# A change to a kernel

A Trainium2 kernel in raw Bass. Each change is traced through the code before it is run; then its result is given, and at the end why.

## The inputs

From the reference program:

~~~python
D_MODEL = 1024
BATCH = 1
SEQ = 256
DEPTH = 2
DEC_BATCH = 8
DEC_SEQ = 4
PAST_LEN = 2048
PAGE_SIZE = 128
D_MIX = D_MODEL
GROUP_W = D_MIX // 4
H_A = 4
HD_A = GROUP_W // H_A
CONV_W = 4
LRU_C = 8.0
H_B = 4
DK_B = GROUP_W // H_B
DV_B = GROUP_W // H_B
H_C = 4
DK_C = GROUP_W // H_C
DV_C = GROUP_W // H_C
H_D = 4
DK_D = GROUP_W // H_D
DV_D = GROUP_W // H_D
CHUNK = 64
ROPE_BASE = 10000.0
D_FF = 2816
N_EXPERTS = 8
TOP_K = 2
D_FF_EXPERT = 1408
N_DENSE = (DEPTH + 1) // 2
N_MOE = DEPTH // 2
ALPHA = (2.0 * DEPTH) ** 0.25
BETA = (8.0 * DEPTH) ** -0.25
LN_EPS = 1e-5
HEAD_EPS = 1e-6
NEG_BIG = -1e30
LB_FLOOR = 1e-30
PROJ_SIZES = (GROUP_W, GROUP_W,
              H_B * DK_B, H_B * DK_B, H_B * DV_B, H_B * DV_B, H_B, H_B,
              H_C * DK_C, H_C * DK_C, H_C * DV_C, H_C * DV_C,
              H_D * DK_D, H_D * DK_D, H_D * DV_D, H_D * DV_D)
D_IN = sum(PROJ_SIZES)
kernel_name = 'hybrid_rglru_mlstm_retnet_hgrn2_decode_step'
~~~

The reference program's inputs, by name, type and shape:

~~~text
x_prompt: float32 [1, 256, 1024]
x_sample: float32 [8, 4, 1024]
state_rglru_h: float32 [2, 8, 256]
state_rglru_conv: float32 [2, 8, 3, 256]
state_mlstm_C: float32 [2, 8, 4, 64, 64]
state_mlstm_n: float32 [2, 8, 4, 64]
state_mlstm_m: float32 [2, 8, 4]
state_ret_S: float32 [2, 8, 4, 64, 64]
state_hgrn_S: float32 [2, 8, 4, 64, 64]
w_in: float32 [2, 1024, 3592]
w_out: float32 [2, 1024, 1024]
ln_mix_g: float32 [2, 1024]
ln_mix_b: float32 [2, 1024]
ln_ffn_g: float32 [2, 1024]
ln_ffn_b: float32 [2, 1024]
conv_w: float32 [2, 4, 256]
conv_b: float32 [2, 256]
lru_wr: float32 [2, 4, 64, 64]
lru_br: float32 [2, 256]
lru_wi: float32 [2, 4, 64, 64]
lru_bi: float32 [2, 256]
lru_lambda: float32 [2, 256]
mlstm_bi: float32 [2, 4]
mlstm_bf: float32 [2, 4]
mlstm_norm_g: float32 [2, 256]
ret_norm_g: float32 [2, 256]
hgrn_lb: float32 [2, 256]
hgrn_norm_g: float32 [2, 256]
ffn_w1: float32 [1, 1024, 2816]
ffn_w3: float32 [1, 1024, 2816]
ffn_w2: float32 [1, 2816, 1024]
moe_router: float32 [1, 1024, 8]
moe_router_b: float32 [1, 8]
moe_w1: float32 [1, 8, 1024, 1408]
moe_w3: float32 [1, 8, 1024, 1408]
moe_w2: float32 [1, 8, 1408, 1024]
~~~

## The kernel

This version passes the check below. Parts that the changes do not touch are left out, as marked.

~~~python
from contextlib import ExitStack
import numpy as np
import concourse.bass as bass
from concourse import mybir
F32 = mybir.dt.float32
U32 = mybir.dt.uint32
ALU = mybir.AluOpType
ACT = mybir.ActivationFunctionType
AX_X = mybir.AxisListType.X
P = 128
D, KT = 1024, 8
SEQ, NB, DSEQ = 256, 8, 4
NS = NB * DSEQ
T = SEQ + NS
DEPTH, GW, NH, HD = 2, 256, 4, 64
PAST = 2048
D_FF, NE, D_FE = 2816, 8, 1408
GATE_COL = 2 * GW + 4 * GW
NPT = 28
XA, GA, QB, KB, VB, OB, QC, KC, VC, GC, QD, FD, ID, GD = range(0, NPT, 2)
ALPHA = (2.0 * DEPTH) ** 0.25
LN_EPS, HEAD_EPS = 1e-5, 1e-6
VAR_FLOOR = 1e-37
TINY = 2.0 ** -60
WP = 3 + SEQ + NB * (3 + DSEQ)
WC = WP - 3
SC = 3 + SEQ
WS = SEQ + P + NS
LEVELS = (64, 32, 16, 8, 4, 2, 1)
NEG = -1e30
ORDER = (FD, QD, KB, QB, XA, VB, KC, QC, ID, VC, GA, GD, GC, OB)
# ... lines 32 to 38 stand in the diff
SEVEN_GROUPS = ((0, 2), (2, 5), (5, 7))
OUT_PE, OUT_DV = "p1 p5 p6 p2 p7 p3".split(), "s1 s5 u2 u3 low".split()
CAP, NG, GT = 96, 3, 32
HALVES = slice(0, P), slice(P, T)
TH = T // 2
TOKEN_HALVES = slice(0, TH), slice(TH, T)
LN_HALVES = TOKEN_HALVES, HALVES, HALVES[::-1]
ROWS_ORDER = (1, 0, 2)
NUP, KH, KD = 11, KT // 2, 11
HALF_OUT, HALF_DOWN = 6, 5
NCH = 4
CH, CO = D_FE // NCH, D // NCH
FT = D_FE // P
UP_SLOTS = [((0, 1), (6, 7), (2, 3))[n % 3] if n < 8 else ((0, 1), (6, 7))[n % 2] for n in range(NUP)]
DOWN_SLOTS = ((2, 3, 4), (8, 9, 10))
U1_BANKS = [(0, 1, 2), (6, 7, 3)] + [(0, 1, 2) if e % 2 == 0 else (3, 4, 5) for e in range(2, NE)]
W1_AT = (0, 1, 9, 10, 11, 12, 13, 14)
W3_AT = (2, 3, 4, 15, 5, 6, 7, 8)
STORES = 3 * 2 + 2
HR = P // NH
VEC = {}
for _name, _rows in (("ln_mix_g", 16), ("ln_mix_b", 16), ("ln_ffn_g", 16), ("ln_ffn_b", 16), ("conv_w", 16),
                     ("conv_b", 4), ("lru_br", 4), ("lru_bi", 4), ("lru_lambda", 4), ("mlstm_norm_g", 4),
                     ("ret_norm_g", 4), ("hgrn_norm_g", 4), ("hgrn_lb", 4)):
    VEC[_name] = (sum(r for _, r in VEC.values()), _rows)
NVEC = sum(r for _, r in VEC.values())
COLS = {}
for _name, _n in (("vectors", NVEC), ("state_cols", 160), ("gate_bias", 2 * DEPTH), ("m0", DEPTH * NB),
                  ("router", KT * HR), ("router_bias", NE)):
    COLS[_name] = (sum(n for _, n in COLS.values()), _n)
NCOL = sum(n for _, n in COLS.values())
SEMAPHORES = """
early_tables_in tables_in columns_in x_in_0 x_in_1 first_panel_in spin_ready gate_weights_in levels_zeroed lru_in s0_in prep prep_exp
in_ps in_ev sx_in_0 sx_in_1 sx_t sx_w sx_pe sx_ac sx_dv swap_k_in swap_q_in out_ps out_x up_ps ffn_h down_ps down_x x_ready mixed vm_ready states_stored
w_sums dw_sums x_sums h_sums ffn_pe ffn_dv ffn_ac
gate_ps gate_dv gate_ac lru_ps lru_dv lru_ac hg_ps hg_dv hg_ac ret_ps ret_dv ret_ac ml_ps ml_dv ml_ac
th_ac
x_sum ln_mean_ps ln_sq ln_fold ln_var_ps ln_xc ln_sd ln_xn z_xc dve_chain
y_stored lgp_ps lgp_done logits_ps first_xe xtk_ps xtk_done flag_ready lg_ready xg_zeroed small_zeroed sel_done pos_ps count_ps places_done oh_ready oh_ps
idx_ready gate_exp x_sent xgt_in_0 xgt_in_1 xe_done d_x d_x_ps u1_step u3_step u3_last ht_done dn_step
moe_s moe_h y_ev y_last y_sent gh_ready gh_ps gt_ready comb_ps base_ready sample_in z_total zs_ps glo_in_0 glo_in_1 glo_in_2 ln_room dl_step ghi_in_0 ghi_in_1 ghi_in_2 ln_rows_in z_sq z_sd y_rows gate_row d_up
d_dn d_ye d_gate_ps
""".split()
STEPS = {
    "gate_ps": "gates gif mcol mb",
    "gate_dv": "gsb lif abs rows mcol",
# ... lines 85 to 115 left out
def shape_tables():
    parts, where, at = [], {}, 0
    def put(name, a):
        nonlocal at
        a = np.asarray(a, np.float32)
        full = np.zeros((P,) + a.shape[1:], np.float32)
        full[:a.shape[0]] = a
        flat = full.reshape(P, -1)
# ... lines 124 to 132 left out
    put("lnmean", np.full((P, P), 1.0 / D))
# ... lines 134 to 178 left out
def decoder_kernel(nc, A, out, tab, where):
    with ExitStack() as ctx:
        def sb(name, shape):
            return ctx.enter_context(nc.sbuf_tensor(name, shape, F32))
        S = {n: ctx.enter_context(nc.semaphore(n)) for n in SEMAPHORES}
        def mark(name, step, l):
            return S[name], len(STEPS[name]) * l + STEPS[name].index(step) + 1
# ... lines 186 to 201 left out
        def ev(tile, l):
            panel = ORDER.index(tile - tile % 2)
            if panel in SEVEN:
                return seven_out(l, SEVEN.index(panel), 1)
            return S["in_ev"], N_IN * l + dense(2 * panel + tile % 2) + 1
# ... lines 207 to 214 left out
        def done(ins, name, step, l):
            issued[name] += 1
            assert issued[name] == mark(name, step, l)[1], (name, step, l)
            ins.then_inc(S[name], 1)
        loaded = {}
        full = [ctx.enter_context(nc.semaphore(f"slot_full_{i}")) for i in range(11)]
# ... lines 221 to 224 left out
        UP = sb("up_slots", [P, 11, 2048])
# ... lines 226 to 305 left out
        def slot(s):
            return UP[:, s, :].rearrange("p (k n) -> p k n", k=8)
# ... lines 308 to 327 left out
        w_in, w_out, f_w1, f_w3, f_w2 = (panels(n) for n in ("w_in", "w_out", "ffn_w1", "ffn_w3", "ffn_w2"))
# ... lines 329 to 336 left out
        gsb = cut(scr, 5562 + 3 * 576, 1, T)[:, 0]
# ... lines 338 to 345 left out
        ATALL = mixed[:, 2:6].rearrange("p k t -> p (k t)")
        AT = ATALL[:, 0:2 * NH * P].rearrange("p (c h i) -> p c h i", c=2, h=NH)
        ATs = ATALL[0:NS, 2 * NH * P:2 * NH * P + NH * NS].rearrange("p (h i) -> p h i", h=NH)
# ... lines 349 to 363 left out
        TOPI = ctx.enter_context(nc.sbuf_tensor("top_index", [P, 3, 8], U32))
        SLOT = ctx.enter_context(nc.sbuf_tensor("slot_index", [P, 3, 3], U32))
        FLAG = ctx.enter_context(nc.sbuf_tensor("sparse_flag", [1, 1], mybir.dt.int32))
        XG = nc.dram_tensor("expert_tokens", (NE * CAP, D), F32, kind="Internal").ap()
        YG = nc.dram_tensor("expert_rows", (NE * CAP, D), F32, kind="Internal").ap()
        block = ctx.enter_context(nc.Block())
        def level_view(x, s):
            w = SEQ if s >= DSEQ else T
            b = x[:, :, 0:w].rearrange("p a (n h s) -> p a n h s", h=2, s=s)
            return b[:, :, :, 0], b[:, :, :, 1]
        def right(x, e):
            return x.rearrange("p (n h s) -> p n h s", h=2, s=LEVELS[e])[:, :, 1]
        def right_only(x, e):
            return x.rearrange("p (n s) -> p n s", s=LEVELS[e])
        def values_of(kind, rows, t):
            at, step = VALUES_AT[kind]
            return VT[rows, t, at:at + NH * step].rearrange("p (h v) -> p h v", v=step)[:, :, 0:HD]
        def s0(kind):
            return S0[:, kind].rearrange("p (a b v) -> p a b v", a=2, b=NB)
        @block.sync
        def _(sp):
            def x_half_in(i):
                k = slice(4 * i, 4 * i + 4)
                sp.dma_start(X[:, k], A["x"].rearrange("p (k t) -> p k t", k=KT)[:, k]).then_inc(S[f"x_in_{i}"], 16)
            def refill(s, key, src, nk=KT):
                loaded[key] = loaded.get(("n", s), 0) + 16
                loaded["n", s] = loaded[key]
                sp.dma_start(UP[:, s, 0:nk * 256], src).then_inc(full[s], 16)
            def down_in(m):
                for j, s in enumerate(DOWN_SLOTS[m % 2]):
                    nk = min(8, 22 - 8 * j)
                    refill(s, ("down", m, j), f_w2[0][m][:, 2048 * j:2048 * j + 256 * nk], nk)
            for l in range(DEPTH):
                if l:
                    sp.wait_ge(*mark("gate_ps", "gates", l - 1))
                sp.dma_start(WG[:, :, :], A["w_gates"][l].rearrange("p (k n) -> p k n", k=KT)).then_inc(S["gate_weights_in"], 16)
                if l == 0:
                    x_half_in(0)
                if l:
                    sp.wait_ge(S["up_ps"], 11)
                def seven_in(q):
                    b = SEVEN_BUF[q]
                    loaded["seven", l, q] = loaded.get(("n seven", b), 0) + 16
# ... lines 407 to 431 stand in the diff
                sp.wait_ge(*seven_group("sx_pe", l, 0, 2))
                seven_in(2)
                sp.wait_ge(*seven_group("sx_pe", l, 1, 2))
                seven_in(3)
                sp.wait_ge(*seven_group("sx_pe", l, 2, 2))
                dense_in(8)
                sp.wait_ge(*seven_group("sx_pe", l, 3, 2))
                seven_in(4)
                sp.wait_ge(*mark("ml_ps", "states", l))
                refill(5, ("out", l, 3), w_out[l][3])
                sp.wait_ge(S["in_ps"], N_IN * l + dense(2 * 8 + 1) + 1)
                seven_in(5)
                sp.wait_ge(*seven_group("sx_pe", l, 4, 2))
                seven_in(6)
                sp.wait_ge(*seven_group("sx_pe", l, 5, 2))
                seven_in(7)
                sp.wait_ge(*seven_group("sx_pe", l, 6, 2))
                dense_in(13)
                sp.wait_ge(*seven_group("sx_pe", l, 7, 2))
                for u in range(3):
                    refill(2 + u, ("out", l, u), w_out[l][u])
                sp.wait_ge(*seven_out(l, N_SEVEN - 1, 1))
                if l == 0:
                    refill(1, ("up", 0, 1), f_w3[0][0])
                    sp.wait_ge(S["in_ps"], N_IN)
                    refill(0, ("up", 0, 0), f_w1[0][0])
                if l == 0:
                    for n in range(1, NUP):
                        if n == 1:
                            sp.wait_ge(*mark("mixed", "B", 0))
                        elif n == 2:
                            sp.wait_ge(S["out_ps"], 2)
                        elif n > 2:
                            sp.wait_ge(S["up_ps"], n - 2 if n < 8 else n - 1)
                        for j, (s, w) in enumerate(zip(UP_SLOTS[n], (f_w1, f_w3))):
                            refill(s, ("up", n, j), w[0][n])
                        if n == 7:
                            sp.wait_ge(S["up_ps"], 6)
                            down_in(0)
                    sp.wait_ge(S["up_ps"], NUP)
                    down_in(1)
                    for m in range(2, 4):
                        sp.wait_ge(S["down_ps"], m - 1)
# ... lines 475 to 505 left out
            sp.wait_ge(S["in_ps"], 2 * N_IN)
            first_pair(W1_PAIR, w1_full, w1, 0)
            sp.wait_ge(*mark("mixed", "B", 1))
# ... lines 509 to 530 left out
            last_down_weights()
            sp.wait_ge(S["base_ready"], 1)
            for c in range(NCH):
                sp.dma_start(ZLAST[GT * c:GT * c + GT, :], XTK[0:NS, 2, CO * c:CO * c + CO]).then_inc(S["sample_in"], 16)
            yp = out["y_prompt"].rearrange("a (t p) d -> (a t) p d", p=P)
            for t in range(2):
                sp.wait_ge(S["y_rows"], t + 1)
                sp.dma_start(yp[t], XTK[:, t]).then_inc(S["y_stored"], 16)
            sp.wait_ge(S["y_rows"], 3)
            ys = out["y_sample"].rearrange("b t d -> (b t) d")
            for c in range(NCH):
                sp.dma_start(ys[:, CO * c:CO * c + CO], ZLAST[GT * c:GT * c + GT, :]).then_inc(S["y_stored"], 16)
            sp.wait_ge(S["y_stored"], 16 * (2 + NCH))
        @block.gpsimd
        def _(pool):
            def weight_sum(n, i):
                w, (s1, s2, s4) = UPB[n], UPSUM[n % 2]
                a11, a12, a21, a22 = (w[:, :, k:k + KH, b:b + P] for b in (0, P) for k in (0, KH))
                if i == 0:
                    for j, s in enumerate(UP_SLOTS[n]):
                        pool.wait_ge(full[s], loaded["up", n, j])
                    pool.tensor_tensor(s1, a21, a22, ALU.add).then_inc(S["w_sums"], 1)
                if i == 1:
                    pool.wait_ge(S["w_sums"], 4 * n + 1)
                    pool.tensor_tensor(s2, s1, a11, ALU.subtract).then_inc(S["w_sums"], 1)
                if i == 2:
                    pool.tensor_tensor(a21, a11, a21, ALU.subtract).then_inc(S["w_sums"], 1)
                if i == 3:
                    pool.wait_ge(S["w_sums"], 4 * n + 2)
                    pool.tensor_tensor(s4, a12, s2, ALU.subtract).then_inc(S["w_sums"], 1)
            pool.dma_start(CO_[:, :], A["columns"]).then_inc(S["columns_in"], 16)
            pool.memset(scr[:, 5562:7866], 0.0).then_inc(S["levels_zeroed"], 1)
            for l in range(DEPTH):
                if l:
                    pool.wait_ge(S["lru_ps"], l)
                else:
                    pool.wait_ge(S["tables_in"], 16)
                pool.dma_start(LW[:, :, :, :], A["lru_w"][l].rearrange("p (r a n) -> p r a n", r=2, a=2)).then_inc(S["lru_in"], 16)
                if l:
                    pool.wait_ge(S["states_stored"], 16 * STORES * l)
                for kind in range(3):
                    pool.dma_start(S0[:, kind], A["states"][l, kind]).then_inc(S["s0_in"], 16)
                if l:
                    pool.wait_ge(S["out_ps"], 1)
# ... lines 575 to 580 stand in the diff
                        tb("batchmask").unsqueeze(2).to_broadcast([P, NB, HD]), ALU.mult).then_inc(S["vm_ready"], 1)
                pool.wait_ge(*mark("ml_ac", "vt", l))
                values(VM_ML, 0)
                if l == 0:
                    for e in range(NE):
                        pool.dma_start(XG[CAP * e:CAP * e + CAP, :], tab[0:CAP, 0:D]).then_inc(S["xg_zeroed"], 16)
                pool.wait_ge(*mark("lru_dv", "out", l))
                pool.wait_ge(*mark("hg_ac", "vt", l))
                values(VM_HG, 2)
                pool.wait_ge(*mark("ret_ac", "vt", l))
                pool.wait_ge(*mark("ml_dv", "rr", l))
                values(VM_RET, 1)
                def store(dst, src, **kw):
                    pool.dma_start(dst, src, **kw).then_inc(S["states_stored"], 16)
                def store_states(kind):
                    store(out["prompt_states"][l, kind], PFIN[:, kind].rearrange("p a v -> p (a v)"))
                    store(out["sample_states"][l, kind], S0[:, kind])
                pool.wait_ge(*mark("ml_dv", "states", l))
                store_states(0)
                store(out["mlstm_m"][l], M1[0:P:HR, :])
                pool.wait_ge(*mark("hg_dv", "states", l))
                store_states(2)
                pool.wait_ge(*mark("lru_dv", "out", l))
                store(out["columns"][l], OUTC[:, 0:90])
                pool.wait_ge(*mark("ret_dv", "states", l))
                store_states(1)
            pool.wait_ge(S["xg_zeroed"], 16 * NE)
            pool.wait_ge(S["xtk_done"], 6)
            pool.wait_ge(S["idx_ready"], 1)
            pool.wait_ge(S["first_xe"], 1)
            for t in range(3):
                if t == 1:
                    pool.wait_ge(S["xe_done"], 1)
                r = P if t < 2 else NS
                for n in range(2):
                    pool.indirect_dma_start(XG, bass.IndirectOffsetOnAxis(ap=SLOT[0:r, n, t:t + 1], axis=0),
                                            XTK[0:r, t, :], None).then_inc(S["x_sent"], 16)
            pool.wait_ge(S["x_sent"], 96)
            def expert_tokens(e):
                src = XG[CAP * e:CAP * e + CAP, :].rearrange("(g t) (q n) -> q t g n", g=NG, q=NCH)
                for q in range(NCH):
                    pool.dma_start(XGT[e % 2][GT * q:GT * q + GT], src[q]).then_inc(S[f"xgt_in_{e % 2}"], 16)
            expert_tokens(1)
# ... lines 624 to 639 left out
            for t in (2, 0, 1):
                rows_back(0, t, S[f"glo_in_{t}"])
                rows_back(1, t, S[f"ghi_in_{t}"])
            pool.wait_ge(S["states_stored"], 16 * DEPTH * STORES)
        @block.tensor
        def _(pe):
            def mm(o, lhsT, rhs, start=True, stop=True):
                return pe.matmul(o, lhsT, rhs, start=start, stop=stop)
            def tr(o, src, k):
                return pe.transpose(o, src, ident[0:k, 0:k])
            def spin(n, bank):
                for _ in range(n):
                    mm(PS[:, bank, 0:T], tb("lnmean"), tb("cos"))
            def mean(q, h, evicted, count):
                c = LN_HALVES[q][h]
                pe.wait_ge(S["x_sum"], 2 * q + h + 1)
                if h:
                    pe.wait_ge(S["ln_xc"], 4 * q + 2)
                mm(PS[:, 6, c], tb("lnmean"), XS[:, c], True, False)
                pe.wait_ge(evicted, count)
                mm(PS[:, 6, c], tb("lnmean"), X[:, 6, c], False, False)
                mm(PS[:, 6, c], tb("lnmean"), X[:, 7, c], False, True).then_inc(S["ln_mean_ps"], 1)
            def variance(q, h):
                c = LN_HALVES[q][h]
                pe.wait_ge(S["ln_fold"], 2 * q + h + 1)
                if h:
                    pe.wait_ge(S["ln_sd"], 2 * q + 1)
                for k in range(4):
                    last = mm(PS[:, 7, c], tb("lnmean"), SQS[q][:, k, c], k == 0, k == 3)
                last.then_inc(S["ln_var_ps"], 1)
            def tile_out(bank, w, nk, rhs, k0=0, kend=None, c=slice(0, T)):
                kend = nk if kend is None else kend
                for k in range(nk):
                    last = mm(PS[:, bank, c], w(k), rhs[:, k0 + k, c], k0 + k == 0, k0 + k == kend - 1)
                return last
            def x_half(q, h, k):
                pe.wait_ge(S["x_ready"], 2 * KT * q + KT * h + k + 1)
            def mix(l):
                A_, B_, C_ = 2, 4, 6
                def need(name, step):
                    pe.wait_ge(*mark(name, step, l))
                def end(ins, name, step):
                    done(ins, name, step, l)
# ... lines 683 to 695 stand in the diff
                    for c in cols:
                        last = tile_out(i % 2, lambda k: w[:, k, i % 2 * P:i % 2 * P + P], KT, X, c=c)
# ... lines 698 to 704 stand in the diff
                        last.then_inc(S["in_ps"], 1)
                def seven(q, start, end):
                    blocks = BLOCKS[SEVEN_BUF[q]]
                    b1, b2 = X[:, 0:KH], X[:, KH:KT]
                    products = ((blocks[0], b1[:, :, 0:TH]), (blocks[1], b2[:, :, 0:TH]), (blocks[2], TX[:, 3]),
                                (blocks[6], TX[:, 0]), (blocks[4], TX[:, 1]), (blocks[3], TX[:, 2]), (blocks[5], b2[:, :, TH:T]))
                    for j in range(start, end):
                        g = 0 if j < 2 else 1 if j < 5 else 2
                        at = j - SEVEN_GROUPS[g][0]
                        bank = (3 * q + g) % 2
                        if j == 0:
                            pe.wait_ge(S[f"sx_in_{SEVEN_BUF[q]}"], loaded["seven", l, q])
                        if at == 0:
                            if g == 2:
                                pe.wait_ge(*seven_group("sx_ac", l, q, 0))
                            elif SEVEN[q] - 1 in SEVEN:
                                pe.wait_ge(*seven_group("sx_ac", l, q - 1, g + 1))
                            else:
                                pe.wait_ge(S["in_ev"], N_IN * l + dense(2 * SEVEN[q] - 2 + bank) + 1)
                        if j == 2:
                            pe.wait_ge(S["sx_t"], 4 * l + 4)
                        if j == 3:
                            pe.wait_ge(*seven_sum(l, q, 0))
                        if j == 4:
                            pe.wait_ge(*seven_sum(l, q, 1))
                        if j == 5:
                            pe.wait_ge(*seven_sum(l, q, 2))
                        if j == 6:
                            pe.wait_ge(*seven_sum(l, q, 3))
                        w, x = products[j]
                        for k in range(KH):
                            last = mm(PS[:, bank, TH * at:TH * at + TH], w[:, k], x[:, k], k == 0, k == KH - 1)
                        if j + 1 == SEVEN_GROUPS[g][1]:
                            last.then_inc(S["sx_pe"], 1)
                def rows_of(h):
                    return HD * (h % 2), h // 2
                def tokens(t):
                    return P if t < 2 else NS
                def gates(c):
                    pe.wait_ge(S["gate_weights_in"], 16 * (l + 1))
                    for k in range(KT):
                        x_half(1, HALVES.index(c), k)
                        j = k % NH
# ... lines 748 to 750 left out
                def gate_rows():
                    need("gate_dv", "gsb")
                    mm(PS[:, B_, 0:T], tb("gatesel")[:, 0], gsb)
                    end(mm(PS[:, B_ + 1, 0:T], tb("gatesel")[:, 1], gsb), "gate_ps", "gif")
# ... lines 755 to 914 left out
                if l == 0:
# ... lines 916 to 920 left out
                    for h, sem in enumerate((S["first_panel_in"], full[0])):
# ... lines 922 to 929 left out
                        for b in range(2):
                            if h and b:
                                pe.wait_ge(S["early_tables_in"], 32)
                                gate_rows()
                            for k in ks:
                                last = mm(PS[:, b, 0:T], slot(0)[:, k, b * P:b * P + P], X[:, k], k == 0, k == KT - 1)
                            if h:
                                last.then_inc(S["in_ps"], 1)
                else:
# ... lines 939 to 944 left out
                    pe.wait_ge(full[1], loaded["in", l, 1])
                    tile_out(3, lambda k: slot(1)[:, k, 0:P], KT, X, c=first)
                    tile_out(6, lambda k: slot(1)[:, k, P:2 * P], KT, X, c=first)
                    gates(second)
                    proj_tile(0, second)
                    gate_rows()
                    proj_tile(1, second)
                    tile_out(3, lambda k: slot(1)[:, k, 0:P], KT, X, c=second).then_inc(S["in_ps"], 1)
                    tile_out(6, lambda k: slot(1)[:, k, P:2 * P], KT, X, c=second).then_inc(S["in_ps"], 1)
# ... lines 954 to 957 left out
                need("gate_dv", "lif")
# ... lines 959 to 963 left out
                need("gate_dv", "mcol")
# ... lines 965 to 1108 left out
            for l in range(DEPTH):
                mix(l)
                pe.wait_ge(*mark("ret_ac", "sd", l))
                first, second = LN_HALVES[2 * l]
                out = S["out_x"], HALF_OUT * l
                def out_tile(u, b, c, bank):
                    for n, k in enumerate((0, 1, 6, 7, 4, 5, 2, 3)):
                        last = mm(PS[:, bank + b, c], slot(2 + u)[:, k, b * P:b * P + P], mixed[:, k, c], n == 0, n == KT - 1)
                    if b:
                        last.then_inc(S["out_ps"], 1)
                pe.wait_ge(full[2], loaded["out", l, 0])
                for part in ((0, 1, 6, 7, 4, 5), (2, 3)):
                    for b in range(2):
                        for n, k in enumerate(part):
                            if b == 0 and n % 2 == 0:
                                pe.wait_ge(S["mixed"], 4 * l + (n // 2 + 1 if len(part) > 2 else 4))
                            last = mm(PS[:, 4 + b, 0:T], slot(2)[:, k, b * P:b * P + P], mixed[:, k], k == 0, k == 3)
# ... lines 1126 to 1133 left out
                pe.wait_ge(full[3], loaded["out", l, 1])
# ... lines 1135 to 1137 left out
                else:
                    w = slot(3)
                    low, high = TOKEN_HALVES
                    pe.wait_ge(*mark("mixed", "B", l))
# ... lines 1142 to 1160 left out
                pe.wait_ge(S["in_ev"], N_IN * (l + 1))
                for u in range(2, 4):
                    pe.wait_ge(full[2 + u], loaded["out", l, u])
# ... lines 1164 to 1175 left out
                if l == 0:
                    def quarter(n, j, k0, b):
                        return UPB[n][:, j, k0:k0 + KH, b * P:b * P + P]
# ... lines 1179 to 1183 left out
                    def up_p1(n):
                        for j in range(2):
                            pe.wait_ge(full[UP_SLOTS[n][j]], loaded["up", n, j])
# ... lines 1187 to 1293 left out
                    for m, (a, b, c) in enumerate(((2, 0, 3), (1, 5, 4), (2, 0, 3))):
                        w = WD[m % 2]
                        for j, s in enumerate(DOWN_SLOTS[m % 2]):
                            pe.wait_ge(full[s], loaded["down", m, j])
# ... lines 1298 to 1318 left out
                        long_product(b, w[:, 1::2, P:256], half_sum(3), False).then_inc(S["down_ps"], 1)
                    early, late = LN_HALVES[1]
                    def down_part(b, j, c, bank):
                        s = DOWN_SLOTS[1][j]
                        pe.wait_ge(full[s], loaded["down", 3, j])
                        return tile_out(bank + b, lambda k: slot(s)[:, k, b * P:b * P + P], min(8, 22 - 8 * j), hid, 8 * j, 22, c)
# ... lines 1325 to 1328 left out
                    last.then_inc(S["down_ps"], 1)
# ... lines 1330 to 1337 left out
                    last.then_inc(S["down_ps"], 1)
# ... lines 1339 to 1414 left out
            def first_up():
                for k0 in (0, KH):
                    for g in range(NG):
                        if k0 == 0:
                            pe.wait_ge(*((S["first_xe"], g + 1) if g < 2 else (S["xe_done"], 1)))
                        for k in range(k0, k0 + KH):
# ... lines 1421 to 1597 left out
        def _(act):
# ... lines 1599 to 1624 left out
            def mix(l):
                def need(name, step):
                    act.wait_ge(*mark(name, step, l))
                def end(ins, name, step):
                    done(ins, name, step, l)
                def tile(i):
                    n = ORDER[i // 2] + i % 2
                    act.wait_ge(S["in_ps"], N_IN * l + dense(i) + 1)
# ... lines 1633 to 1664 left out
                need("gate_dv", "abs")
# ... lines 1666 to 1683 left out
                need("gate_dv", "rows")
# ... lines 1685 to 1695 left out
                need("gate_dv", "mcol")
# ... lines 1697 to 1893 left out
        def _(v):
            chain = [0]
            def link(ins):
                chain[0] += 1
                ins.then_inc(S["dve_chain"], 1)
                v.wait_ge(S["dve_chain"], chain[0])
# ... lines 1900 to 1984 left out
            def mix(l):
                def need(name, step):
                    v.wait_ge(*mark(name, step, l))
# ... lines 1988 to 1994 left out
                def gate_bias():
                    need("gate_ps", "gif")
                    ts(rli, PS[:, 4, 0:T], GB[:, 0, l:l + 1], None, AD)
                    end_wait(ts(rlf, PS[:, 5, 0:T], GB[:, 1, l:l + 1], None, AD), "gate_dv", "lif")
                    end(stt(rtmp, rlf, -1.0, rlf, M, MX), "gate_dv", "abs")
                def gate_rows():
                    need("gate_ac", "ln")
                    link(stt(rlf, rlf, 0.0, rtmp, MN, SU))
                    v.tensor_tensor_scan(rb, tb("keep256"), rlf, 0.0, M, AD)
                    link(cp(rtmp, rlf))
                    link(v.memset(rtmp[:, SEQ:T:DSEQ], NEG))
                    link(tt(N0S[:, 48:56], rlf[:, SEQ:T:DSEQ], M0[:, l, :], AD))
                    link(cp(rlf, rli))
                def gate_maxima():
# ... lines 2009 to 2018 left out
                    end(tt(rtmp[:, SEQ:T].rearrange(four, b=NB), rli[:, SEQ:T].rearrange(four, b=NB), aend, AD),
                        "gate_dv", "rows")
                def gate_cols():
# ... lines 2022 to 2024 left out
                    end_wait(cp(mcol[:, 2, 1, 0:1], PS[:, 6, 20:21]), "gate_dv", "mcol")
# ... lines 2026 to 2155 left out
                        st = S0[:, 0, 512 * p:512 * p + 512]
                        last = tt(st, st, PS[:, 4 + p, :], AD)
                    end(last, "ml_dv", "states")
                k_, q_, b_, lg = k_hg, q_hg, b_hg, lg_hg
                def forget():
                    v.wait_ge(*ev(FD + 1, l))
                    end(ts(k_, k_, -1.0, 80.0, M, MN), "hg_dv", "kneg")
                    if l == 0:
                        series_on(11, 9)
                    need("hg_ac", "kexp")
                    link(ts(b_, k_, 1.0, None, AD))
                    link(v.reciprocal(b_, b_))
                    for p in range(2):
                        c = 2 * l + p
                        link(stt(k_[:, p], k_[:, p], LC[:, 8 + c:9 + c], b_[:, p], M, M))
                        last = ts(b_[:, p], b_[:, p], LC[:, 8 + c:9 + c], LC[:, 4 + c:5 + c], M, AD)
                    link(last)
                    ts(lg, b_, TINY, None, MX)
                    end(ts(b_, b_, TINY, 1.0 / TINY, MN, M), "hg_dv", "kb")
                def queries():
                    need("hg_ac", "qtanh")
                    link(ts(q_, q_, 0.5, 0.5, M, AD))
                    end(tt(q_, q_, proj[:, QD:QD + 2], M), "hg_dv", "q")
                def decay_sums():
                    need("hg_ac", "ln")
                    link(tt(lg, lg, b_, AD))
                    for p in range(2):
                        last = v.tensor_tensor_scan(b_[:, p], tb("keep128"), lg[:, p], 0.0, M, AD)
                    link(last)
                def boundary(e):
                    s = LEVELS[e]
                    w = SEQ if s >= DSEQ else T
                    bv = b_[:, :, 0:w].rearrange("p a (n s) -> p a n s", s=2 * s)
                    xv = XB[e % 2][:, :, 0:w].rearrange("p a (n s) -> p a n s", s=2 * s)
                    ref = bv[:, :, :, s - 1:s].to_broadcast([P, 2, w // (2 * s), 2 * s])
                    end(tt(xv, bv, ref, SU), "hg_dv", f"x{e}")
                def operands(e):
                    need("hg_ac", f"z{e}")
                    lo = 2 * (e % 2)
                    x, q, k, qo, ko = (level_view(z, LEVELS[e]) for z in (XB[e % 2], q_, k_, LVL[lo], LVL[lo + 1]))
                    tt(qo[1], q[1], x[1], M)
                    end_wait(tt(ko[0], k[0], x[0], M), "hg_dv", f"l{e}")
                def merge(e, bank):
# ... lines 2199 to 2204 stand in the diff
                    for odd in range(2):
                        dst = ATALL[:, 0:2 * NH * P].rearrange("p (c o i) -> p c o i", o=2, i=P)[:, :, odd]
                        dsts = ATs[:, odd:NH:2]
                        if e == NL - 1:
                            last = v.copy_predicated(dst, mask.unsqueeze(1).to_broadcast([P, 4, P]),
                                                     PS[:, bank + odd, :].rearrange("p (c i) -> p c i", c=4))
                            continue
                        s = LEVELS[e]
                        halves, both = "p c (n h s) -> p c n h s", "p (c n s) -> p c n s"
                        last = v.copy_predicated(
                            dst.rearrange(halves, h=2, s=s)[:, :, :, 1],
                            right(mask, e).unsqueeze(1).to_broadcast([P, 4, HD // s, s]),
                            PS[:, bank + odd, 0:4 * HD].rearrange(both, c=4, s=s))
                        if e >= NL - 3:
                            n = NS // 2
                            last = v.copy_predicated(
                                dsts.rearrange(halves, h=2, s=s)[:, :, :, 1],
                                right(mask[0:NS, 0:NS], e).unsqueeze(1).to_broadcast([NS, 2, n // s, s]),
                                PS[0:NS, bank + odd, 4 * HD:4 * HD + 2 * n].rearrange(both, c=2, s=s))
                    end(last, "hg_dv", f"m{e}")
                def merge_sample():
                    need("hg_ps", "L7s")
                    mask = tb("levels")[0:NS, NL - 1, 0:NS].bitcast(U32)
                    for odd in range(2):
                        last = v.copy_predicated(ATs[:, odd:NH:2], mask.unsqueeze(1).to_broadcast([NS, 2, NS]),
                                                 PS[0:NS, 6 + odd, 0:2 * NS].rearrange("p (a i) -> p a i", a=2))
                    end(last, "hg_dv", "m7s")
                def chunk_ends():
                    for w, n, s in ((slice(0, SEQ), 2, P), (slice(SEQ, T), NB, DSEQ)):
                        bv = b_[:, :, w].rearrange("p a (n s) -> p a n s", s=s)
                        xv = XB[1][:, :, w].rearrange("p a (n s) -> p a n s", s=s)
                        last = tt(xv, bv[:, :, :, s - 1:s].to_broadcast([P, 2, n, s]), bv, SU)
                    end(last, "hg_dv", "ends")
                def token_sums():
                    if l:
                        v.wait_ge(S["x_ready"], 4 * KT)
                        v.wait_ge(S["down_ps"], 3)
                    else:
                        v.wait_ge(S["x_in_0"], 16)
                        v.wait_ge(S["x_in_1"], 16)
                    b11, b12, b21, b22 = (X[:, k:k + KH, c] for k in (0, KH) for c in TOKEN_HALVES)
                    sig(tt(TX[:, 0], b11, b12, SU), S["sx_t"], 4 * l + 1)
                    sig(tt(TX[:, 1], b22, TX[:, 0], AD), S["sx_t"], 4 * l + 2)
                    tt(TX[:, 2], b12, b22, SU).then_inc(S["sx_t"], 1)
                    tt(TX[:, 3], TX[:, 1], b21, SU).then_inc(S["sx_t"], 1)
                def panel_sums(q, steps=(0, 1, 2, 3)):
                    w11, w12, w22, w21, s2, s4, s1 = BLOCKS[SEVEN_BUF[q]]
                    if 0 in steps:
                        v.wait_ge(S[f"sx_in_{SEVEN_BUF[q]}"], loaded["seven", l, q])
                        tt(s1, w21, w22, AD).then_inc(S["sx_w"], 1)
                        v.wait_ge(*seven_sum(l, q, 0))
                    if 1 in steps:
                        tt(s2, s1, w11, AD).then_inc(S["sx_w"], 1)
                    if 2 in steps:
                        tt(w21, w21, w11, AD).then_inc(S["sx_w"], 1)
                    if 3 in steps:
                        v.wait_ge(*seven_sum(l, q, 1))
                        tt(s4, s2, w12, AD).then_inc(S["sx_w"], 1)
                (p1, p2), (p4, p5, p6), (p7, p3) = ([a[:, i] for i in range(a.shape[1])] for a in SEVEN_OUT)
                def first_outputs(q):
                    tile = ORDER[SEVEN[q]]
                    v.wait_ge(*seven_group("sx_ac", l, q, 1))
                    tt(proj[:, tile, 0:TH], p1, p2, AD)
                    sig(tt(p6, p6, p1, SU), *seven_out(l, q, 0))
                def last_outputs(q):
                    tile = ORDER[SEVEN[q]]
                    v.wait_ge(*seven_group("sx_ac", l, q, 2))
                    tt(p3, p3, p5, AD)
                    link(tt(p7, p7, p6, AD))
                    tt(proj[:, tile, TH:T], p3, p6, SU)
                    sig(tt(proj[:, tile + 1].rearrange("p (h t) -> p h t", h=2), p7.unsqueeze(1).to_broadcast([P, 2, TH]),
                           SEVEN_OUT[1][:, 0:2], SU), *seven_out(l, q, 1))
                def panel_outputs(q):
                    first_outputs(q)
                    last_outputs(q)
                if l:
                    v.wait_ge(S["states_stored"], 16 * STORES * l)
                else:
                    v.wait_ge(S["early_tables_in"], 32)
                    v.wait_ge(S["levels_zeroed"], 1)
                    series()
                need("gate_ps", "gates")
                end(cp(gsb, PS[:, 2, 0:T]), "gate_dv", "gsb")
                token_sums()
                gate_bias()
                if l == 0:
                    series_on(15, 13)
# ... lines 2292 to 2304 stand in the diff
                operands(1)
                gate_maxima()
                merge(0, 2)
                boundary(3)
                operands(2)
                gate_cols()
                merge(1, 4)
                boundary(4)
                panel_sums(0)
                panel_sums(1)
                operands(3)
                need("gate_ac", "mb")
                v.wait_ge(*ev(QB + 1, l))
                link(tt(QH[:, 0], proj[:, QB:QB + 2, SEQ:T], IS, M))
                n0 = STC[:, 128 + 16 * l:144 + 16 * l].rearrange("p (b w) -> p w b", b=NB)
                end(tt(QN.rearrange("p w (b t) -> p w b t", b=NB), QH[:, 0].rearrange("p w (b t) -> p w b t", b=NB),
                       n0.unsqueeze(3).to_broadcast([P, 2, NB, DSEQ]), M), "ml_dv", "qs")
                merge(2, 6)
                panel_outputs(0)
                conv()
                merge(3, 2)
                boundary(5)
                operands(4)
                weights(4, 0, "ml_dv", "w01")
                panel_outputs(1)
                weights(6, 1, "ml_dv", "w23")
                merge(4, 2)
                boundary(6)
                panel_sums(2)
                operands(5)
                keys(6, 0, "ml_dv")
                if l == 0:
                    series_on(3, 1)
                    decay_const()
                panel_outputs(2)
                panel_sums(3)
                lru_decay()
                chunk_ends()
                lru_gain()
                merge(5, 2)
                operands(6)
                mlstm_outputs()
                merge(6, 2)
# ... lines 2348 to 2424 left out
            def down_weight_sum(m, i):
# ... lines 2426 to 2428 left out
                if i == 0:
                    if m == 0:
                        v.wait_ge(S["up_ps"], NUP - 1)
                    for j, s in enumerate(DOWN_SLOTS[m % 2]):
                        v.wait_ge(full[s], loaded["down", m, j])
# ... lines 2434 to 2442 left out
            def weight_sum(n, i):
                w, (s1, s2, s4) = UPB[n], UPSUM[n % 2]
                a11, a12, a21, a22 = (w[:, :, k:k + KH, b:b + P] for b in (0, P) for k in (0, KH))
                if i == 0:
                    for j, s in enumerate(UP_SLOTS[n]):
                        v.wait_ge(full[s], loaded["up", n, j])
# ... lines 2449 to 2472 left out
            for l in range(DEPTH):
# ... lines 2474 to 2483 left out
                else:
                    ow = slot(3)
# ... lines 2486 to 2488 left out
                    v.wait_ge(*mark("mixed", "B", l))
                    v.wait_ge(full[3], loaded["out", l, 1])
# ... lines 2491 to 2554 left out
                if l == 0:
# ... lines 2556 to 2608 left out
                    def down_panel(m, a, b, c):
# ... lines 2610 to 2636 left out
                        v.wait_ge(S["down_ps"], m + 1)
# ... lines 2638 to 2646 left out
                    v.wait_ge(S["down_ps"], 4)
# ... lines 2648 to 2652 left out
                    v.wait_ge(S["down_ps"], 5)
# ... lines 2654 to 2850 left out
def _arrays(a):
# ... lines 2852 to 2865 left out
    w = _exchanged(a["w_in"], 2, [128 * tile + 128 + (8 if tile >= QC else 0) for tile in (OB, GC, GD)])
# ... lines 2867 to 2870 left out
    arrays["w_in"] = panels
# ... lines 2872 to 2922 left out
~~~

## The check

Each version is built for the chip and then run in the instruction-level simulator with its race detector on. The run must end, and the outputs must be finite and agree with the reference within bounds. A version can fail by a data race, a semaphore race, a deadlock, NaN or inf, wrong values, a read of memory that it has not written, or a refusal by the build. The simulator fills memory that was never written with NaN and refuses most reads of bytes that still belong to an earlier tile. The race detector takes semaphore waits and drains, with what follows from them, as order. Queue order serves between TensorE's matmuls and transposes, except in the row-tile case below; on another engine it does not order a compute instruction's write after an earlier compute instruction's read, whatever the distance. It also counts as data races, when nothing orders them, two engines on one PSUM bank and 32-partition quadrant, reads included; two matmuls from different row tiles of one tiling mode into one bank and quadrant; and two Pool instructions in which different Q7 cores both read or both write the same 16 partitions, the cores being counted from each operand's start partition. A wait on an engine's compute instruction covers its earlier compute instructions. Most reads of SBUF or PSUM bytes last written under another tensor's name are refused, padding included.

## Change 1, to the kernel above

~~~diff
--- before.py
+++ after.py
@@ -32,7 +32,7 @@
 SEVEN = (4, 5, 6, 7, 9, 10, 11, 12)
 N_SEVEN = len(SEVEN)
 DENSE = tuple(panel for panel in range(len(ORDER)) if panel not in SEVEN)
-DENSE_SLOT = {0: 0, 1: 1, 2: 0, 3: 1, 8: 2, 13: 0}
+DENSE_SLOT = {0: 0, 1: 1, 2: 0, 3: 1, 8: 2, 13: 0}, {0: 0, 1: 1, 2: 5, 3: 0, 8: 2, 13: 0}
 SEVEN_BUF = (0, 1, 0, 1, 1, 0, 1, 0)
 N_IN = 2 * len(DENSE)
 SEVEN_AT = (4096, 0)
@@ -407,25 +407,27 @@
                     loaded["n seven", b] = loaded["seven", l, q]
                     sp.dma_start(UPF[:, SEVEN_AT[b]:SEVEN_AT[b] + 2048], w_in[l][SEVEN[q]]).then_inc(S[f"sx_in_{b}"], 16)
                 def dense_in(i):
-                    refill(DENSE_SLOT[i], ("in", l, i), w_in[l][i])
+                    refill(DENSE_SLOT[l][i], ("in", l, i), w_in[l][i])
                 for i in range(4):
-                    if i >= 2:
-                        sp.wait_ge(S["in_ps"], N_IN * l + 2 * i - 2)
+                    if l == 0 and i >= 2:
+                        sp.wait_ge(S["in_ps"], 2 * i - 2)
+                    if l and i == 2:
+                        sp.wait_ge(S["down_ps"], 3)
+                    if l and i == 3:
+                        sp.wait_ge(S["in_ps"], N_IN * l + 2)
                     if l == 0 and i == 0:
                         sp.dma_start(UP[:, 0, 0:1024], w_in[0][0][:, 0:1024]).then_inc(S["first_panel_in"], 16)
                         x_half_in(1)
                         loaded["in", 0, 0] = loaded["n", 0] = 16
                         sp.dma_start(UP[:, 0, 1024:2048], w_in[0][0][:, 1024:2048]).then_inc(full[0], 16)
                     else:
-                        refill(i % 2, ("in", l, i), w_in[l][i])
+                        dense_in(i)
                     if l == 0 and i == 0:
                         sp.dma_start(TB[:, 0:P], tab[:, 0:P]).then_inc(S["early_tables_in"], 16)
                         sp.dma_start(TB[:, late_tb:], tab[:, late_tb:]).then_inc(S["early_tables_in"], 16)
                     if l == 0 and i == 1:
                         sp.dma_start(TB[:, P:late_tb], tab[:, P:late_tb]).then_inc(S["tables_in"], 16)
                     if i == 2:
-                        if l:
-                            sp.wait_ge(S["down_ps"], 3)
                         seven_in(0)
                 sp.wait_ge(S["in_ps"], N_IN * l + 8)
                 seven_in(1)
@@ -575,6 +577,9 @@
                     for n in range(2):
                         for i in range(4):
                             weight_sum(n, i)
+                if l:
+                    pool.wait_ge(*mark("gate_dv", "gsb", l))
+                pool.memset(ATALL, 0.0).then_inc(S["levels_zeroed"], 1)
                 def values(vm, kind):
                     pool.tensor_tensor(
                         vm.rearrange("p (b v) -> p b v", b=NB), SAMPLE_VALUES[kind].unsqueeze(1).to_broadcast([P, NB, HD]),
@@ -683,13 +688,13 @@
                 def tile_ready(i):
                     panel, bank = i // 2, i % 2
                     if bank == 0:
-                        pe.wait_ge(full[DENSE_SLOT[panel]], loaded["in", l, panel])
+                        pe.wait_ge(full[DENSE_SLOT[l][panel]], loaded["in", l, panel])
                     if panel - 1 in SEVEN:
                         q = SEVEN.index(panel - 1)
                         pe.wait_ge(*seven_group("sx_ac", l, q, max(g for g in range(3) if (3 * q + g) % 2 == bank)))
                     elif panel:
                         pe.wait_ge(S["in_ev"], N_IN * l + dense(i - 2) + 1)
-                    return DENSE_SLOT[panel]
+                    return DENSE_SLOT[l][panel]
                 def proj_tile(i, *cols):
                     cols = cols or (slice(0, T),)
                     w = slot(tile_ready(i))
@@ -698,7 +703,7 @@
                     if cols[-1].stop == T:
                         last.then_inc(S["in_ps"], 1)
                 def tile_piece(i, k0, k1):
-                    w = slot(tile_ready(i) if k0 == 0 else DENSE_SLOT[i // 2])
+                    w = slot(tile_ready(i) if k0 == 0 else DENSE_SLOT[l][i // 2])
                     for k in range(k0, k1):
                         last = mm(PS[:, i % 2, 0:T], w[:, k, i % 2 * P:i % 2 * P + P], X[:, k], k == 0, k == KT - 1)
                     if k1 == KT:
@@ -2199,6 +2204,8 @@
                     need("hg_ps", f"L{e}")
                     if l == 0 and e == 0:
                         v.wait_ge(S["tables_in"], 16)
+                    if e == 0:
+                        v.wait_ge(S["levels_zeroed"], 2 + l)
                     if e:
                         need("hg_dv", f"m{e - 1}")
                     mask = tb("levels")[:, e].bitcast(U32)
@@ -2292,13 +2299,12 @@
                 forget()
                 queries()
                 v.memset(VT[:, 0:2, HD:NH * (HD + 1):HD + 1], 1.0)
-                link(v.memset(ATALL, 0.0))
                 decay_sums()
                 boundary(0)
                 boundary(1)
-                gate_rows()
                 operands(0)
                 boundary(2)
+                gate_rows()
                 if l == 0:
                     series_on(7, 5)
                     halve_biases()
~~~

### Trace

1. The hunks, in order.
 - `DENSE_SLOT` becomes a pair of dicts, one per layer. Layer 1 moves panel 2 from slot 0 to 5 and panel 3 from slot 1 to 0.
 - SP: `dense_in` indexes by layer. For layer 1, panel 2 waits `down_ps` 3 instead of `in_ps` 14, and panel 3 waits `in_ps` 14. The `down_ps` wait moves from before `seven_in(0)` to before panel 2.
 - Pool: a new `pool.memset(ATALL, 0.0)` per layer increments `levels_zeroed`; in layer 1 it follows a wait on `gate_dv` "gsb".
 - PE: `tile_ready` and `tile_piece` index by layer.
 - DVE `merge`: at e == 0 it waits `levels_zeroed` 2 + l.
 - DVE sequence: `link(v.memset(ATALL, 0.0))` goes away, and `gate_rows()` moves behind `operands(0)` and `boundary(2)`.

2. Layer 0 loads. `DENSE_SLOT[0]` gives slots 0, 1, 0, 1, equal to the old `i % 2`. The waits are `in_ps` 2 and 4, as before with l = 0. The i == 0 special branch keeps its text. `DENSE = (0, 1, 2, 3, 8, 13)`, so `N_IN` is 12. Nothing changes for layer 0.

3. Layer 1, panel 3 into slot 0. Does `in_ps` 14 free slot 0? PE runs `proj_tile(0, second)` and `proj_tile(1, second)`. `LN_HALVES[1]` is `HALVES`, whose second part stops at T, so these two give 13 and 14. Panel 1's increments (15, 16) follow in program order, and the Trainium skill states that matmuls complete in program order. At 14 both tiles of panel 0 are finished, so slot 0 is free. Panel 1 stays in slot 1, which suits the literal `slot(1)` lines. `loaded["in", 1, 3]` is now counted on `full[0]`, and `tile_ready(6)` waits on `full[DENSE_SLOT[1][3]]`, the same semaphore.

4. Layer 1, panel 2 into slot 5. Who used slot 5 before?
 - `refill(5, ("out", 0, 3), ...)` put 16 on `full[5]`; PE reads it as `slot(2 + u)` with u = 3, before any down work.
 - `UP_SLOTS` names 0, 1, 2, 3, 6, 7 and `DOWN_SLOTS` names 2, 3, 4 and 8, 9, 10, so neither loads slot 5.
 - Any down sums held there by a view in left-out lines would serve down panels 0 to 2; panel 3 is computed with plain `tile_out`. PE's reads for those end by `down_ps` 3, the new wait.
 The definitions of such views are left out. No printed line writes slot 5 between `down_ps` 3 and panel 2's products.

5. The end of panel 2's stay. `refill(5, ("out", 1, 3), ...)` follows `mark("ml_ps", "states", 1)`. That PE step needs mLSTM values, whose panel VB is `ORDER[5]`, a later panel than panel 2, so PE has finished panel 2 by then. Does `full[5]` race? Its values are 16, 32, 48. PE's wait for 16 precedes `down_ps` 3, and its wait for 32 precedes "states"; each next DMA is issued only after the earlier wait has passed. Closed.

6. `seven_in(0)` in layer 1 loses its old `in_ps` 14 and keeps `down_ps` 3, which now stands at the start of the same trip. It writes `UPF[:, 4096:6144]`. If `UPF` is `UP` flattened (its line is left out, but `dense_in(8)` to slot 2 behind q = 2 fits this), that is slot 2. Slot 2 last held down panel 2, read by PE until `down_ps` 3. Panel 3 of the down product uses 8, 9, 10. The DVE sums for panel 2 come before PE's last product for it. Closed on the printed lines. `seven_in(1)` still waits `in_ps` 20, after all four dense panels, so slots 0 and 1 are both free.

7. SP progress. The layer 1 order is `up_ps` 11, panels 0 and 1, `down_ps` 3, panel 2, `seven_in(0)`, `in_ps` 14, panel 3. The down loads for m = 2, 3 were issued earlier in the layer 0 trip, so `down_ps` 3 can arrive. `in_ps` 14 needs only panels 0 and 1. No cycle.

8. Pool memset. ATALL is fp32 SBUF at partitions 0 to 127, legal for Pool; both Pool memsets use the same core-to-partition map. In layer 0 it follows the `tables_in` wait and nothing orders it after DVE's `series()`. Could the series use ATALL as scratch? The old code zeroed ATALL between `series_on(11, 9)` and `series_on(7, 5)`, and the series ran on during the merges that fill ATALL, so its running state cannot live there. The series body is left out.

9. Layer 1 memset. Earlier accesses to `mixed` include PE's out products and DVE's writes of layer 0. "gsb" follows `gate_ps` "gates" of layer 1, later on PE than those products, and it is a later DVE instruction than those writes. Writers of ATALL in layer 1 before merge 0: none is printed. Does the wait block Pool work that "gsb" needs? `weight_sum` for n = 0, 1 stands before it, and so do the state stores of layer 0 that DVE awaits through `states_stored`. Gates of layer 1 need nothing later from Pool. No deadlock.

10. `levels_zeroed` counts: scr gives 1, layer 0 gives 2, layer 1 gives 3. DVE waits 1, then 2 in `merge(0)`, then 3. All increments come from one engine in FIFO order, so a threshold names a single memset. The wait stands before the first `copy_predicated`, and ATs lies inside ATALL (columns 1024 to 1151), so it is zeroed too.

11. The removed `link` was also a DVE completion wait. What relied on it? `decay_sums` reads `lg` and `b_`, last written by DVE in `forget`, with "kb" on the last. It first does `need("hg_ac", "ln")`. The ACT side is left out, but the logarithm takes what "kb" finishes, so its wait has to cover both writes. `q_` is read in `operands(0)` after the links of `decay_sums`, which cover every earlier DVE instruction, including the VT memset.

12. `gate_rows` moved. Before, its links also stood between `boundary(1)` and `operands(0)`. `operands(0)` needs `hg_ac` "z0", made by ACT from `x0`, and `k_`, `q_` are already covered. `boundary(2)` overwrites `XB[0]` after `operands(0)`'s `end_wait`, in the old order. Could `operands(0)` clobber rli, rlf or rtmp through LVL[0], LVL[1]? `gate_maxima` uses these rows after `operands(0)` and `operands(1)` in the old order too, so they are not aliased to LVL. XB is excluded likewise: `boundary(0)` and `boundary(1)` already preceded `gate_rows`.

13. Marks and cycles. `gate_rows` calls no `end`; it only advances `dve_chain`, so the `done` order for `gate_dv` and `hg_dv` is unchanged. "rows" still comes from `gate_maxima` after `operands(1)`. ACT's "ln" needed "abs" before and still does; `operands(0)` waits on z0, which depends on x0, already issued. Nothing outside DVE can observe `gate_rows` before "rows". Inside it, each read after write still has its own `link`.

14. Weighing. No printed line yields a fault. The riskiest accesses are the early load into slot 5, closed by `sp.wait_ge(S["down_ps"], 3)`, and the Pool memset, closed by `v.wait_ge(S["levels_zeroed"], 2 + l)`. The remaining doubt is an unprinted tenant of slot 5 or of ATALL, which would be a data race. The forecast is a pass.

Verdict before the run: it passes the check (chance of passing: 77 in 100).

### Result

The version passed the check.

## Why change 1 passed

A near version failed with a data race:

~~~text
RaceCondition: Single-core race (core 0)
WRITE(up_slots) without proper synchronization with prior op READ(up_slots) which is PE instruction #1647, but this WRITE is only synchronized with PE instructions through #1635. The current op is SDMA packets on HWDGE queue of SP (qSPDynamicHW) engines 0,1,2,3,4,5,6,7,8,9,10,11,12,13,14,15 (#62 on engine 0).
Prior Instruction I-2710 :  PE Matmult wait:S[h_sums]>=1 out=[dt.float32@ps_set+1536:[[4096, 128], [1, 144]]] in=[dt.float32@mix_or_moe_set:[[8588, 128], [1, 144]], dt.float32@up_slots_set+11968:[[22528, 128], [1, 128]]] start_tensor_calc=True stop_tensor_calc=False tile_size=(128, 128) tile_position=(0, 0) 
[cut]
~~~

From that version to this one:

~~~diff
--- before.py
+++ after.py
@@ -412,4 +412,6 @@
                     if l == 0 and i >= 2:
                         sp.wait_ge(S["in_ps"], 2 * i - 2)
+                    if l and i == 2:
+                        sp.wait_ge(S["down_ps"], 3)
                     if l and i == 3:
                         sp.wait_ge(S["in_ps"], N_IN * l + 2)
@@ -427,6 +429,4 @@
                         sp.dma_start(TB[:, P:late_tb], tab[:, P:late_tb]).then_inc(S["tables_in"], 16)
                     if i == 2:
-                        if l:
-                            sp.wait_ge(S["down_ps"], 3)
                         seven_in(0)
                 sp.wait_ge(S["in_ps"], N_IN * l + 8)
~~~

The easiest place to break was layer 1's early load of panel 2. `DENSE_SLOT[1]` sends it to slot 5, and the load no longer waits for `in_ps`. Slot 5 is elements 10240 to 12287 of each `up_slots` row. No printed DMA of the down projection targets it, yet it is in use.

The near version's message shows this: a PE matmul with `wait:S[h_sums]>=1` reads `up_slots_set+11968`, which lies in slot 5, and an SP DMA overwrites it ordered only through PE #1635, not #1647. The message does not number the down panel. Likely it is m = 2: SP's last printed down wait before was `down_ps` 2, from m = 3, and output offset 1536 is bank 3, the third bank of `(2, 0, 3)`.

The differing lines move `sp.wait_ge(S["down_ps"], 3)`. In the near version it stood after the panel 2 load and guarded only `seven_in(0)`. Here it stands before the load and covers both.

The rule comes from the check and the message: a DMA write needs a semaphore order after earlier PE reads. In the kernel before the change, panel 2 went to slot 0, so this overwrite did not exist.

The Pool memset is held by "gsb" in layer 1 before it and by `v.wait_ge(S["levels_zeroed"], 2 + l)` after it.

On a chip. No chip run of this version is shown, and a pass in the simulator leaves that open.

The trace in hindsight. Step 4 decided it: it asked who used slot 5 and placed any hidden down sums under down panels 0 to 2, ended by `down_ps` 3. The near run confirms such a tenant. Recounted: `in_ps` 13 and 14, `full[5]` 16, 32, 48, `seven_in(1)` at 20, ATs at columns 1024 to 1151. 

Steps 4 and 6 rested on left-out view definitions. Step 8 rested on the unprinted series body, step 11 on the unprinted ACT wait before "ln", and step 12 partly on `gate_maxima`. The pass settles for the simulator the doubts about hidden tenants of slot 5 and ATALL.

To carry over. When a prefetch is sent to a buffer that no DMA seems to be using, find compute scratch that shares those bytes, and check that the wait for its last reader stands before the load itself and not only before the next one.
